# A change to a kernel

A Trainium2 kernel in raw Bass. Each change is traced through the code before it is run; then its result is given, and at the end why.

## The inputs

From the reference program:

~~~python
D_MODEL = 1024
BATCH = 1
SEQ = 256
DEPTH = 2
RET_HEADS = 4
RET_DK = 128
RET_DV = 128
RET_CHUNK = 128
ROPE_BASE = 10000.0
RET_QK_W = RET_HEADS * RET_DK
RET_V_W = RET_HEADS * RET_DV
POOL_WINDOWS = (2, 4, 8, 16)
POOL_GROUPS = 4
POOL_GROUP_DIM = 128
POOL_W = POOL_GROUPS * POOL_GROUP_DIM
SSM_HEADS = 16
SSM_HEAD_DIM = 64
SSM_INNER = SSM_HEADS * SSM_HEAD_DIM
SSM_GROUPS = 2
SSM_STATE = 128
SSM_CONV = 4
SSM_CHUNK = 128
SSM_XBC = SSM_INNER + 2 * SSM_GROUPS * SSM_STATE
FOX_HEADS = 4
FOX_HEAD_DIM = 128
FOX_BLOCK = 128
FOX_W = FOX_HEADS * FOX_HEAD_DIM
N_BRANCH = 4
D_FF = 2816
N_SUBLAYERS = 3
RMS_EPS = 1e-6
GN_EPS = 1e-5
IN_SIZES = (RET_QK_W, RET_QK_W, RET_V_W, RET_V_W, POOL_W, SSM_INNER, SSM_XBC, SSM_HEADS, FOX_W, FOX_W, FOX_W, FOX_HEADS, N_BRANCH * D_MODEL)
IN_WIDTH = 2 * RET_QK_W + 2 * RET_V_W + POOL_W + SSM_INNER + SSM_XBC + SSM_HEADS + 3 * FOX_W + FOX_HEADS + N_BRANCH * D_MODEL
F32 = jnp.float32
_drawn_inputs = setup_inputs
def setup_inputs(seed: int = 0) -> dict:
    key = jax.random.key(seed)
    ks = jax.random.split(key, 24)
    nrm = jax.random.normal
    L, D = DEPTH, D_MODEL
    dt0 = jnp.exp(jax.random.uniform(ks[15], (L, SSM_HEADS), minval=np.log(1e-3), maxval=np.log(1e-1)))
    return {
        "x": nrm(ks[0], (BATCH, SEQ, D), F32),
        "c": nrm(ks[1], (BATCH, D), F32),
        "w_ada": nrm(ks[2], (L, D, 3 * N_SUBLAYERS * D), F32) * D ** -0.5,
        "b_ada": nrm(ks[3], (L, 3 * N_SUBLAYERS * D), F32) * 0.01,
        "norm_pre": 1.0 + 0.05 * nrm(ks[4], (L, N_SUBLAYERS, D), F32),
        "norm_post": 1.0 + 0.05 * nrm(ks[5], (L, N_SUBLAYERS, D), F32),
        "w_ffn_in": nrm(ks[6], (L, 2, D, 2 * D_FF), F32) * D ** -0.5,
        "w_ffn_out": nrm(ks[7], (L, 2, D_FF, D), F32) * D_FF ** -0.5,
        "w_in": nrm(ks[8], (L, D, IN_WIDTH), F32) * D ** -0.5,
        "b_forget": 2.0 + 0.5 * nrm(ks[9], (L, FOX_HEADS), F32),
        "pool_w": nrm(ks[10], (L, POOL_GROUPS, POOL_GROUP_DIM, POOL_GROUP_DIM), F32) * POOL_GROUP_DIM ** -0.5,
        "pool_scale": 1.0 + 0.1 * nrm(ks[11], (L, POOL_W), F32),
        "conv_w": nrm(ks[12], (L, SSM_CONV, SSM_XBC), F32) * SSM_CONV ** -0.5,
        "conv_b": nrm(ks[13], (L, SSM_XBC), F32) * 0.01,
        "dt_bias": dt0 + jnp.log(-jnp.expm1(-dt0)),
        "a_log": jnp.log(jax.random.uniform(ks[14], (L, SSM_HEADS), minval=1.0, maxval=16.0)),
        "d_skip": 1.0 + 0.1 * nrm(ks[16], (L, SSM_HEADS), F32),
        "ssm_norm": 1.0 + 0.05 * nrm(ks[17], (L, SSM_INNER), F32),
        "w_ret_out": nrm(ks[18], (L, RET_V_W, D), F32) * RET_V_W ** -0.5,
        "w_pool_out": nrm(ks[19], (L, POOL_W, D), F32) * POOL_W ** -0.5,
        "w_ssm_out": nrm(ks[20], (L, SSM_INNER, D), F32) * SSM_INNER ** -0.5,
        "w_fox_out": nrm(ks[21], (L, FOX_W, D), F32) * FOX_W ** -0.5,
        "w_out": nrm(ks[22], (L, D, D), F32) * D ** -0.5,
    }
def setup_inputs(seed=0):
    import zlib
    import numpy as np
    out = dict(_drawn_inputs(seed))
    spreads = {}
    factors = {'conv_b': 8.0, 'd_skip': 3.166, 'ssm_norm': 3.044, 'b_ada': 2.692, 'pool_scale': 2.704}
    for name, (base, spread) in spreads.items():
        noise = np.random.default_rng([zlib.crc32(name.encode()), seed]).standard_normal(out[name].shape)
        drawn = base * np.exp(spread * noise) if base else spread * noise
        out[name] = __import__('jax').numpy.asarray(drawn.astype(out[name].dtype))
    for name, factor in factors.items():
        out[name] = (out[name] * factor).astype(out[name].dtype)
    return out
~~~

## The kernel

This version passes the check below. Parts that the changes do not touch are left out, as marked.

~~~python
from contextlib import ExitStack
import numpy as np
import concourse.bass as bass
from concourse import mybir
F32 = mybir.dt.float32
F32R = mybir.dt.float32r
I32 = mybir.dt.int32
ACT = mybir.ActivationFunctionType
ALU = mybir.AluOpType
AX_X = mybir.AxisListType.X
P = 128
D = 1024
T = 256
TT = T // P
KD = D // P
# ... lines 16 to 18 left out
HEADS = 4
SH = 16
SHD = 64
HALF = 512
# ... lines 23 to 28 stand in the diff
N_FFN = N_IN + KF
TAIL = 6
LAST = 3
N_RAW = 8
N_HI = 7
# ... lines 34 to 36 left out
MIX += [("xbc", C_XBC + HALF * j, 4, False) for j in range(3)]
MIX += [("fq", C_FQ + T * j, 2, False) for j in range(2)] + [("fk", C_FK + T * j, 2, False) for j in range(2)]
MIX += [("sz", C_SZ + T * j, 2, False) for j in range(4)]
for _b, _n in ((1, 2), (None, 0), (2, 4), (3, 2), (0, 2)):
    if _b is None:
        MIX += [("rq", C_RQ, 4, False), ("rk", C_RK, 4, False), ("rv", C_RV, 4, True), ("rg", C_RG, 4, True)]
        continue
    for _p in range(2):
        MIX += [("gate", C_GL + _b * D + _p * HALF, 4, True),
                (("ret", "pool", "ssm", "fox")[_b], _p * HALF, _n, True)]
MIX_AT = [sum(m[2] for m in MIX[:i]) for i in range(len(MIX))]
WOUT = MIX_AT[-1] + MIX[-1][2]
N_MIX = WOUT + KD
# ... lines 50 to 85 left out
BASE = [sum(COUNT[:s]) for s in range(SUBS + 1)]
CHUNKS = BASE[SUBS]
def is_dtff(g):
    s = max(i for i in range(SUBS) if BASE[i] <= g)
    return s % 3 == 1 and g - BASE[s] == at_unit("dtff")
def landings(g):
    s = max(i for i in range(SUBS) if BASE[i] <= g)
    return 2 if is_dtff(g) or s % 3 != 1 and g - BASE[s] < N_IN else 1
LANDED = [16 * sum(landings(h) for h in range(g % N_RAW, g + 1, N_RAW)) for g in range(CHUNKS)]
# ... lines 95 to 135 left out
V_SSMN, V_PSC, V_CB, V_CW, V_B20, V_ALOG, V_DSK = (0, 8, 12, 24, 72, 92, 108)
# ... lines 137 to 164 left out
        self.sem, self.per = sem, per
    def at(self, turn, n):
        return turn * self.per + n
class Order:
    def __init__(self, eng, sem):
        self.eng, self.sem, self.n = eng, sem, 0
# ... lines 171 to 202 left out
def build(nc, x_d, c_d, w_ada, b_ada, norm_pre, norm_post, w_ffn_in, w_ffn_out, w_in, pool_w, w_ret_out, w_pool_out,
          w_ssm_out, w_fox_out, w_out, vecs_d, consts_d, out_d):
    with ExitStack() as ctx:
        ctx.enter_context(nc.allow_non_contiguous_dma(reason="small per-layer vectors"))
        cursor = [(nc.sbuf_base + 255) // 256 * 256]
        def at(name, shape, dt, offset):
            return nc.alloc_sbuf_tensor_at(name, shape, dt, offset=offset)
# ... lines 210 to 221 left out
        X, _ = sb("x_res", [P, TT, D])
        Y, _ = sb("y_tok", [P, TT, D])
        HB, _ = sb("h_both", [P, KD, 2, T], F32R)
        HH, HL = HB[:, :, 0, :], HB[:, :, 1, :]
        RAW, raw_off = sb("w_raw", [P, N_RAW, D])
        WL = at("w_lo", [P, N_RAW, D], F32R, raw_off)
        WH, _ = sb("w_hi", [P, N_HI, D], F32R)
        KC, _ = sb("consts", [P, K_N])
        ACC, acc_off = sb("ada_acc", [P, 3 * D])
        ACCL = at("ada_acc_lo", [P, 3 * D], F32R, acc_off)
        SLAB, _ = sb("ada_slab", [P, 2, D])
        AROW, _ = sb("scale_row", [P, D])
        GROW, _ = sb("gate_row", [P, D])
        VECS, _ = sb("vectors", [P, DEPTH, V_N])
        SMALL, _ = sb("small_columns", [P, 24])
        CS, _ = sb("c_silu", [P, KD])
        ONE = SMALL[:, 0:2]
        ONER, _ = sb("one_rounded", [P, 1], F32R)
        SY = SMALL[:, 2:6]
        SX = SMALL[:, 6:10]
        NV, _ = sb("newton_v", [P, 8])
        NT, _ = sb("newton_t", [P, 8])
# ... lines 244 to 249 left out
        ZF = at("dt_by_feature", [P, T], F32, dg_off)
        AR = at("decay_rows", [P, T], F32R, dg_off)
        SEL, _ = sb("row_selector", [P, 20], F32R)
        RB = SMALL[:, 18:20]
        TB = SMALL[:, 20:22]
        RSTD, _ = sb("rstd", [P, 8])
        RSSM, _ = sb("rstd_ssm", [P, TT])
        Z20, _ = sb("z20", [P, 2, 20])
# ... lines 258 to 261 left out
        DTV, _ = sb("dt", [P, 2, 16])
        DA, _ = sb("da", [P, 2, 64])
        AEXP, _ = sb("a_exp", [P, 20])
        ACUM, _ = sb("a_cum", [P, 2, 20])
        VMEAN, _ = sb("ret_v_mean", [P, TT, HEADS])
        MX, _ = sb("fox_max", [P, 2, HEADS])
        SUM, _ = sb("fox_sum", [P, 2, HEADS])
        RIN, _ = sb("fox_rsum", [P, 2, HEADS])
# ... lines 270 to 276 left out
        AH, _ = wk("act_hi", [P, KF, T], F32R)
        AL, _ = wk("act_lo", [P, KF, T], F32R)
        GS, gs_off = wk("gate_silu", [P, 2, TT, T])
        JUNK = at("squares", [P, HALF], F32, gs_off)
        A32, _ = wk("act_full", [P, 2, TT, T])
        U32, _ = wk("up_sum", [P, TT, T])
        LOPART, _ = wk("gate_up_lo", [P, 4, T])
        cursor_work[0] = work
        PSLAB, _ = wk("ada_slab_first", [P, ADA_FIRST, D])
        cursor_work[0] = work
        SZ, _ = wk("z_silu", [P, 8, T])
# ... lines 288 to 293 left out
        FV, _ = wk("fox_v", [P, TT, HEADS * P])
# ... lines 295 to 300 left out
        RV = at("ret_v", [P, TT, HEADS * P], F32, pu_off)
        RG = at("ret_g", [P, TT, HEADS * P], F32, pw_off)
        RQ, rq_off = wk("ret_q", [P, HEADS, T])
        RK, rk_off = wk("ret_k", [P, HEADS, T])
# ... lines 305 to 310 stand in the diff
        YRT = at("ret_by_token", [P, TT, HEADS * P], F32, scr_off)
        RSQ = at("ret_squares", [P, TT, HEADS * P], F32, scr_off + HEADS * 384 * 4)
        SQS = at("squares_ssd", [P, 8, T], F32, xdt_off)
        CB = at("c_b_products", [P, 2, 384], F32, rk_off)
# ... lines 315 to 318 left out
        PS = ctx.enter_context(nc.psum_tensor("ps", [P, 8, HALF], F32))
# ... lines 320 to 327 left out
        def vec(l, a, n=1):
            return VECS[:, l, a:a + n]
# ... lines 330 to 333 left out
        ident = con(K_ID, P)
        one = ONE[:, 0:1]
        ones = one.to_broadcast([P, P])
        def part(n):
            return ACC[:, n * D:(n + 1) * D]
        landed = [sem(f"chunk_landed{s}") for s in range(N_RAW)]
        w_hi = sem("w_hi_split")
        w_lo = sem("w_lo_split")
# ... lines 342 to 394 left out
        zf_ok = Signal(sem("dt_by_feature_ready"), 1)
        zt_ps = Signal(sem("dt_by_token_in_psum"), 1)
# ... lines 397 to 472 left out
        def _(sp):
            def chunk(g):
# ... lines 475 to 478 left out
                if g >= N_RAW:
                    sp.wait_ge(w_used, g - N_RAW + 1)
                r = g % N_RAW
                raw = RAW[:, r, :]
                def load(dst, src):
                    sp.dma_start(dst, src).then_inc(landed[r], 16)
                if s % 3 != 1:
                    f = (s % 3) // 2
                    if c < N_IN:
                        u, q = unit_of(s, c)
                        for k in range(2):
                            rows = slice((2 * q + k) * P, (2 * q + k + 1) * P)
                            v = w_ffn_in[l, f, rows, :].rearrange("p (g n) -> p g n", g=2)
                            load(raw[:, k * HALF:(k + 1) * HALF].rearrange("p (g n) -> p g n", g=2),
                                 v[:, :, u * T:(u + 1) * T])
                    else:
                        k = c - N_IN
                        load(raw, w_ffn_out[l, f, k * P:(k + 1) * P, :])
                elif c >= WOUT:
                    k = c - WOUT
                    load(raw, w_out[l, k * P:(k + 1) * P, :])
                else:
# ... lines 501 to 507 stand in the diff
                    if MIX_OF[c] in HALVES:
                        load(raw.rearrange("p (k n) -> p k n", k=4),
                             w_in[l, 4 * j * P:(4 * j + 4) * P, col:col + T].rearrange("(k p) n -> p k n", p=P))
                        return
                    w = {"ret": w_ret_out, "pool": w_pool_out, "ssm": w_ssm_out, "fox": w_fox_out}.get(name, w_in)
                    load(raw.rearrange("p (k n) -> p k n", k=2),
                         w[l, 2 * j * P:(2 * j + 2) * P, col:col + HALF].rearrange("(k p) n -> p k n", p=P))
# ... lines 515 to 556 left out
            for g in range(8, N_RAW):
# ... lines 558 to 560 left out
            for s in range(SUBS):
                l = s // 3
                for c in range(COUNT[s]):
                    if c == 0:
                        post_row(s)
                    chunk(BASE[s] + c + N_RAW)
# ... lines 567 to 579 left out
            for tt in range(TT):
                for half in range(2):
                    cs = slice(half * HALF, (half + 1) * HALF)
# ... lines 583 to 586 left out
        def _(pe):
            mm = pe.matmul
            def weights(g):
                pe.wait_ge(w_lo_pool if splits_on_pool(g) else w_lo, LO_COUNT[g])
                return WH[:, g % N_HI, :], WL[:, g % N_RAW, :]
            def tok(tt):
                return slice(tt * P, (tt + 1) * P)
            def token_chunk(g, j, banks, hi, lo, kn, tts, lo_ready=None, ahead_of_last=None):
                parts = [(kk, tt) for kk in range(2) for tt in tts]
                if g < 3 * EARLY + 1 and lo_ready is not None:
                    pe.wait_ge(w_hi, g + 1)
                    wh = WH[:, g % N_HI, :]
# ... lines 599 to 601 left out
                    _, wl = weights(g)
# ... lines 603 to 611 left out
                wh, wl = weights(g)
# ... lines 613 to 631 left out
            def half_unit_chunk(g, j, banks, second_bank):
                wh, wl = weights(g)
# ... lines 634 to 645 left out
            def ffn_in(s, c):
# ... lines 647 to 649 left out
                if by_feature(s, u):
# ... lines 651 to 660 left out
                    wh, wl = weights(g)
# ... lines 662 to 693 left out
                token_chunk(g, q, unit_banks(s, u), HH, HL, KD, (0, 1), ready, ahead).then_inc(w_used, 1)
# ... lines 695 to 709 left out
            def first_tokens(s):
# ... lines 711 to 718 left out
                for j in (1, 2, 3):
                    wh = hi_of(j)
# ... lines 721 to 726 left out
                _, wl = weights(BASE[s] + 1)
# ... lines 728 to 734 left out
                wh, wl = weights(BASE[s])
# ... lines 736 to 739 left out
                wh, wl = weights(BASE[s] + 1)
# ... lines 741 to 750 left out
                for j in (2, 3):
                    wh = hi_of(j)
                    for k in (2 * j, 2 * j + 1):
                        first_product(1, k, HH, wh)
                    _, wl = weights(BASE[s] + j)
# ... lines 756 to 769 left out
            def out_chunks(s, c0, n, hi, lo, before):
                for k in range(n - TAIL):
                    before(k)
                    wh, wl = weights(BASE[s] + c0 + k)
# ... lines 774 to 777 left out
                for tt in range(TT):
                    for k in range(n - TAIL, n - LAST):
                        if tt == 0:
                            before(k)
                        wh, wl = weights(BASE[s] + c0 + k)
# ... lines 783 to 786 left out
                    for half in range(2):
                        for k in range(n - LAST, n):
# ... lines 789 to 792 left out
                            wh, wl = weights(BASE[s] + c0 + k)
# ... lines 794 to 821 left out
            def first_rows_of(q):
                out = PS[:, 7, :].rearrange("p (n c) -> p n c", n=2)
                slabs = PSLAB[:].rearrange("p (n k) c -> p n k c", n=2)
                for i, k in enumerate(on_pe(q)):
                    pe.wait_ge(ada_first[piece_of(q, k)], 32)
                    mm(out, CS[:, k:k + 1].to_broadcast([P, P]), slabs[:, :, k, q * QUARTER:(q + 1) * QUARTER], start=(i == 0),
# ... lines 828 to 831 left out
            def first_turn(q):
                for tt in range(TT):
# ... lines 834 to 837 left out
                    for k in range(2):
                        ins = pe.transpose(PS[:, 6, k * T + tt * P:k * T + (tt + 1) * P],
                                           Y[:, tt, (2 * q + k) * P:(2 * q + k + 1) * P], ident)
# ... lines 841 to 887 left out
            def decay_rows(h, out):
                return mm(out, SEL[:, h:h + 1].to_broadcast([P, P]), AR[:], start=True, stop=True)
            def merged_turn(layer, p):
                bank = 4 if p == 0 else 0
                for k in range(4):
                    for tt in range(TT):
                        col = (k % 2) * T + tt * P
                        ins = pe.transpose(PS[:, bank + k // 2, col:col + P],
                                           Y[:, tt, p * HALF + k * P:p * HALF + (k + 1) * P], ident)
                ins.then_inc(mt_ps.sem, 1)
            def mixer_core(layer, c):
# ... lines 899 to 905 stand in the diff
                        pe.wait_ge(small_landed, 16 * N_SMALL)
                    pe.wait_ge(g_ok.sem, g_ok.at(3 * layer + 1, 1))
                    pe.wait_ge(da_ok.sem, da_ok.at(layer, 1))
                    mm(PS[0:64, 6, 0:P], DA[:, 0, :], con(K_T0, P), start=True, stop=True)
# ... lines 910 to 912 left out
                if c == 24:
# ... lines 914 to 917 left out
                    for k in range(8):
                        for tt in range(TT):
                            col = tt * D + k * P
                            ins = pe.transpose(PS[:, 4 + col // 512, col % 512:col % 512 + P],
                                               XBC[:, k, tt * P:(tt + 1) * P], ident)
# ... lines 923 to 983 left out
                if c == 66:
                    pe.wait_ge(sstat_read.sem, sstat_read.at(layer, 1))
                    pe.wait_ge(fpn_ok.sem, fpn_ok.at(layer, 1))
                    for h in range(HEADS):
                        pe.transpose(PS[:, 4 + h, 0:P], SCR[:, 1, h, 0:P], ident)
                        pe.transpose(PS[:, 4 + h, P:T], SCR[:, 1, h, P:T], ident)
                        ins = pe.transpose(PS[:, 4 + h, T:384], SCR[:, 1, h, T:384], ident)
# ... lines 991 to 1002 left out
                if c == 75:
                    pe.wait_ge(rs_ok.sem, rs_ok.at(layer, 1))
                    pe.wait_ge(rvc_ok.sem, rvc_ok.at(layer, 1))
                    for h in range(HEADS):
                        hs = slice(h * P, (h + 1) * P)
# ... lines 1008 to 1011 left out
                if c == 82:
                    pe.wait_ge(yr32_ok.sem, yr32_ok.at(layer, 1))
                    for h in range(HEADS):
                        for tt in range(TT):
                            ins = pe.transpose(quad(6)[:, h, tt * P:(tt + 1) * P], YRT[:, tt, h * P:(h + 1) * P], ident)
# ... lines 1017 to 1030 left out
            def mixer(s):
# ... lines 1032 to 1037 left out
                for i, (name, col, n, by_token) in enumerate(MIX):
                    if name == "fv":
                        continue
                    pair = i % 2
                    for j in range(n):
                        c = MIX_AT[i] + j
# ... lines 1044 to 1055 stand in the diff
                        second_bank = None
                        if j == 0 and i in HALVES and freed[pair][0] is conv_ok:
                            _, count = freed[pair]
                            pe.wait_ge(conv_ok.sem, conv_ok.at(layer, count - 1))
                            def second_bank():
                                pe.wait_ge(conv_ok.sem, conv_ok.at(layer, count))
                        elif j == 0 and freed[pair] is not None:
                            sig, count = freed[pair]
                            pe.wait_ge(sig.sem, sig.at(layer, count))
                        if by_token:
                            hi, lo = HH, HL
# ... lines 1067 to 1071 left out
                            continue
                        if i in HALVES:
                            half_unit_chunk(g, j, 2 * pair, second_bank).then_inc(w_used, 1)
                            continue
                        wh, wl = weights(g)
                        for kk in range(2):
                            k = 2 * j + kk
                            for t in range(4):
                                out = PS[:, 2 * pair + t // 2, (t % 2) * T:(t % 2 + 1) * T]
                                cs = slice(kk * HALF + t * P, kk * HALF + (t + 1) * P)
                                mm(out, wh[:, cs], HH[:, k, :], start=(k == 0 and t % 2 == 0), stop=False)
                                mm(out, wh[:, cs], HL[:, k, :], start=False, stop=False)
                                ins = mm(out, wl[:, cs], HH[:, k, :], start=False, stop=(k == KD - 1 and t % 2 == 1))
# ... lines 1085 to 1109 left out
                out_chunks(s, WOUT, KD, YSH, YSL, before)
            pe.wait_ge(one_ok, 1)
            pe.wait_ge(c_ok, 1)
            def kept_busy(n):
                for i in range(n):
                    mm(PS[:, 5, :], ONER[:, 0:1].to_broadcast([P, P]), ONER[:, 0:1].to_broadcast([P, HALF]), start=True,
                       stop=True)
            pe.wait_ge(first_pre, 16)
            for half in range(2):
                ins = mm(PS[:, 2 + half, :], ONE[0:1, 0:1].to_broadcast([1, P]), AROW[0:1, half * HALF:(half + 1) * HALF],
# ... lines 1120 to 1134 left out
        def _(act):
            fn = act.activation
            state = {"next": 0}
            def split_to(g):
                while state["next"] <= min(g, CHUNKS - 1):
                    n = state["next"]
                    state["next"] += 1
# ... lines 1142 to 1148 stand in the diff
            def slabs_of(s, c):
                for t, i in ADA_ASKED.get((s, c), ()):
                    m = 24 * t + i - ADA_FIRST
                    act.wait_ge(ada_used.sem, ada_used.at(t, i - 1))
# ... lines 1153 to 1173 left out
            def x_square(b, tt):
                for half in range(2):
# ... lines 1176 to 1181 left out
                    cs = slice(half * HALF, (half + 1) * HALF)
# ... lines 1183 to 1197 left out
            def h_hi(b, n):
                tt, bank, k0, blocks = H_PARTS[n]
                act.wait_ge(t_ps, h_parts(b, n + 1))
                fn(HH[:, k0:k0 + blocks, tt * P:(tt + 1) * P],
                   PS[:, bank, 0:blocks * P].rearrange("p (k t) -> p k t", k=blocks), ACT.Copy).then_inc(hh_ok, 1)
            def first_h_hi(q):
                act.wait_ge(t_ps, h_parts(0, q + 1))
                fn(HH[:, 2 * q:2 * q + 2, :], PS[:, 6, :].rearrange("p (k t) -> p k t", k=2), ACT.Copy).then_inc(hh_ok, 1)
# ... lines 1206 to 1228 left out
            def acc_upper_part(n, t):
# ... lines 1230 to 1232 left out
                fn(ACCU[n][0:64, :], part(n)[64:128, :], ACT.Copy).then_inc(acc_act, 1)
            def acc_hi_part(n, t):
                if n == 2:
# ... lines 1236 to 1238 left out
                    fn(ACCH[n][:], part(n), ACT.Copy).then_inc(acc_act, 1)
                    return
                act.wait_ge(acc_dve, acc_steps(n, t) - 1)
                fn(ACCH[n][0:64, :], part(n)[0:64, :], ACT.Copy).then_inc(acc_act, 1)
            def shift_row(t, bank):
                act.wait_ge(sh_ps.sem, sh_ps.at(t - 1, 1))
                fn(SHROW[:].rearrange("p (b n) -> p b n", b=2), PS[:, bank:bank + 2, :], ACT.Copy).then_inc(sh_ok.sem, 1)
            def ffn(s):
                f = 2 * (s // 3) + (s % 3) // 2
                for c in range(N_FFN - TAIL):
                    g = BASE[s] + c
                    for u in ended_at(s, c, 1):
                        if by_feature(s, u):
# ... lines 1252 to 1255 left out
                            fn(LOPART[:], PS[:, b:b + 4, T:2 * T], ACT.Copy).then_inc(lo_copied.sem, 1)
                            act.wait_ge(sum_ok.sem, sum_ok.at(f - 1, summed(u) - 1))
                            fn(GS[:, u % 2, :, :], GS[:, u % 2, :, :], ACT.Silu).then_inc(gs_ok.sem, 1)
                            continue
# ... lines 1260 to 1266 left out
                    for u in ended_at(s, c, 2):
                        if by_feature(s, u):
                            act.wait_ge(a32_ok.sem, a32_ok.at(f, u + 1))
                            fn(AH[:, 2 * u:2 * u + 2, :], A32[:, u % 2, :, :], ACT.Copy).then_inc(ah_ok.sem, 1)
                    for u in ended_at(s, c, 3):
                        if by_feature(s, u):
                            continue
                        act.wait_ge(at_ps, turned(s, u))
                        fn(AH[:, 2 * u:2 * u + 2, :], PS[:, turned_in(s, u), :].rearrange("p (k t) -> p k t", k=2), ACT.Copy)\
# ... lines 1276 to 1293 left out
            def mixer(s):
                layer = s // 3
                n_gate, n_xbc = 0, 0
                for c in range(N_MIX - TAIL):
                    g = BASE[s] + c
                    ended = [i for i, m in enumerate(MIX) if MIX_AT[i] + m[2] == c]
                    if ended:
# ... lines 1301 to 1303 left out
                        both = PS[:, 2 * pair:2 * pair + 2, :]
                        tiles = quad(2 * pair)
                        if name == "fv":
                            done(g)
# ... lines 1308 to 1314 stand in the diff
                        if i in HALVES:
                            done(g)
                            fn(half_unit(i), PS[:, 2 * pair:2 * pair + 2, 0:T], ACT.Copy).then_inc(half_hi.sem, 1)
                        if name == "rv":
                            done(g)
                            fn(RV[:], both, ACT.Copy).then_inc(rv_ok.sem, 1)
# ... lines 1321 to 1323 left out
                        if name == "xbc":
                            done(g)
                            for t in range(4):
                                k = 4 * n_xbc + t
                                ins = fn(XBC[:, k, :], tiles[:, t, :], ACT.Identity, scale=vec(layer, V_CW + 36 + k),
                                         bias=vec(layer, V_CB + k))
# ... lines 1330 to 1332 left out
                        if name in ("rq", "rk"):
# ... lines 1334 to 1338 left out
                            fn(SWAP[0:64, :, :], PS[64:128, 2 * pair:2 * pair + 2, :].rearrange("p b (h i) -> p (b h) i", h=2),
                               ACT.Copy)
                            fn(SWAP[64:128, :, :], PS[0:64, 2 * pair:2 * pair + 2, :].rearrange("p b (h i) -> p (b h) i", h=2),
                               ACT.Copy).then_inc(swap_ok.sem, 1)
# ... lines 1343 to 1358 left out
                            act.wait_ge(conv_ok.sem, conv_ok.at(layer, 2 * n + 2))
                            fn(XBC[:, 4 * n:4 * n + 4, :], XBC[:, 4 * n:4 * n + 4, :], ACT.Silu).then_inc(xbc_ok.sem, 1)
                    if c == 1 and layer == 0:
                        act.wait_ge(ident_landed, 16)
# ... lines 1363 to 1368 stand in the diff
                        act.wait_ge(acum_ps.sem, acum_ps.at(layer, 1))
                        fn(AR[0:64, :], PS[0:64, 6, 0:T], ACT.Copy).then_inc(arh_ok.sem, 1)
                    if c == 9:
                        if layer == 0:
# ... lines 1373 to 1375 left out
                        fn(AEXP[:, 0:16], vec(layer, V_ALOG, 16), ACT.Exp).then_inc(aexp_ok.sem, 1)
                    if c == 29:
                        act.wait_ge(cb_ps.sem, cb_ps.at(layer, 1))
                        fn(CB[:], PS[:, 6:8, 0:384], ACT.Copy).then_inc(cb_ok.sem, 1)
                    if c == 30:
                        act.wait_ge(yp32_ok.sem, yp32_ok.at(layer, 1))
                        fn(YPH[:], SCF[0][:], ACT.Copy).then_inc(yph_ok.sem, 1)
# ... lines 1383 to 1389 left out
                    if c == 56:
                        act.wait_ge(fmx_ok.sem, fmx_ok.at(layer, 1))
                        for h in range(HEADS):
                            for it, cs in ((0, slice(0, P)), (1, slice(P, 384))):
# ... lines 1394 to 1396 left out
                    if c in (58, 59, 60, 62):
                        n = {58: 0, 59: 1, 60: 2, 62: 3}[c]
                        for k in (2 * n, 2 * n + 1):
                            ins = fn(YSH[:, k, :], SZ[:, k, :], ACT.Identity, scale=vec(layer, V_SSMN + k))
                        ins.then_inc(ysh_ok.sem, 1)
                    if c == 67:
                        act.wait_ge(fpt_ps.sem, fpt_ps.at(layer, 1))
                        fn(SCR[:, 0, :, :], PS[:, 4:8, 0:384], ACT.Copy).then_inc(fpt_ok.sem, 1)
                    if c == 69:
                        act.wait_ge(fo_ps.sem, fo_ps.at(layer, 1))
                        fn(YFH[:], quad(4), ACT.Copy).then_inc(yfh_ok.sem, 1)
# ... lines 1408 to 1410 left out
                    if c == 83:
                        act.wait_ge(rturn_ps.sem, rturn_ps.at(layer, 1))
                        fn(YRH[:], quad(6), ACT.Copy).then_inc(yrh_ok.sem, 1)
# ... lines 1414 to 1432 left out
            def merged_hi(layer, p):
                act.wait_ge(mt_ps.sem, mt_ps.at(layer, p + 1))
                fn(YSH[:, 4 * p:4 * p + 4, :], quad(4 if p == 0 else 0), ACT.Copy).then_inc(mh_ok.sem, 1)
            act.wait_ge(one_ok, 1)
            fn(RSSM[:, 0:1], one, ACT.Silu)
            fn(ONER[:], one, ACT.Copy)
# ... lines 1439 to 1453 left out
        def _(dve):
            chain = Order(dve, dve_order)
            state = {"next": 0}
            def split_to(g):
                while state["next"] <= min(g, CHUNKS - 1):
                    n = state["next"]
                    state["next"] += 1
# ... lines 1461 to 1467 stand in the diff
                dve.wait_ge(w_used, g)
            def ada_step(t, i):
                n, k = PARTS[i // 8], i % 8
                m = 24 * t + i
# ... lines 1472 to 1478 left out
                dve.scalar_tensor_tensor(part(n), slab, CS[:, k:k + 1], part(n), ALU.mult, ALU.add)\
                    .then_inc(ada_used.sem, 1)
            def first_steps(q):
                cs = slice(q * QUARTER, (q + 1) * QUARTER)
# ... lines 1483 to 1487 left out
                for m in range(*first_steps_of(q)):
# ... lines 1489 to 1492 left out
                    dve.scalar_tensor_tensor(acc, slabs[:, :, k, cs], CS[:, k:k + 1], acc, ALU.mult, ALU.add)\
# ... lines 1494 to 1499 left out
            def first_h_full(q):
                cs = slice(q * QUARTER, (q + 1) * QUARTER)
# ... lines 1502 to 1506 left out
                for tt in range(TT):
                    ins = dve.scalar_tensor_tensor(Y[:, tt, cs], PS[:, 7, QUARTER:2 * QUARTER], 1.0, Y[:, tt, cs], ALU.add,
                                                   ALU.mult)
                    scaled_at.append(chain.mark(ins))
                for tt in range(TT):
                    chain.need(scaled_at[tt])
                    dve.tensor_tensor(Y[:, tt, cs], Y[:, tt, cs], PS[:, 7, 0:QUARTER], ALU.add)\
# ... lines 1514 to 1516 left out
            def first_h_lo(q):
                dve.wait_ge(hh_ok, h_parts(0, q + 1))
                dve.tensor_tensor(HL[:, 2 * q:2 * q + 2, :], PS[:, 6, :].rearrange("p (k t) -> p k t", k=2),
                                  HH[:, 2 * q:2 * q + 2, :], ALU.subtract).then_inc(hl_ok.sem, 1)
            def scale_row(t, bank):
# ... lines 1522 to 1524 left out
                dve.scalar_tensor_tensor(row, PS[:, bank:bank + 2, :], 1.0, row, ALU.add, ALU.mult).then_inc(a_ok.sem, 1)
# ... lines 1526 to 1531 left out
            def negative_half(tt, sums):
                nh = NH[:, tt:tt + 1]
                chain(dve.tensor_scalar(nh, sums[:, 2 * tt:2 * tt + 1], -0.5 / D, -0.5 * RMS_EPS, ALU.mult, ALU.add))
            def whole_sum(tt, sums):
                nh = NH[:, tt:tt + 1]
                chain(dve.scalar_tensor_tensor(nh, sums[:, 2 * tt + 1:2 * tt + 2], -0.5 / D, nh, ALU.mult, ALU.add))
            def refined(tt, offset):
                nh, r, t = NH[:, tt:tt + 1], RT[:, tt:tt + 1], TB[:, tt:tt + 1]
                chain(dve.scalar_tensor_tensor(t, r, nh, r, ALU.mult, ALU.mult))
                chain(dve.scalar_tensor_tensor(RB[:, tt:tt + 1], t, offset, r, ALU.add, ALU.mult))
# ... lines 1542 to 1626 left out
            def acc_fold(n, t):
                dve.wait_ge(acc_act, acc_steps(n, t) - 1)
                low = part(n)[0:64, :]
                dve.tensor_tensor(low, low, ACCU[n][0:64, :], ALU.add).then_inc(acc_dve, 1)
# ... lines 1631 to 1636 left out
            def ffn(s):
                f = 2 * (s // 3) + (s % 3) // 2
                places = ada_places(s)
                for c in range(N_FFN - TAIL):
                    g = BASE[s] + c
                    for u in ended_at(s, c, 1):
                        done(g)
                        if by_feature(s, u):
# ... lines 1645 to 1648 left out
                            dve.tensor_tensor(U32[:], PS[:, b + 2:b + 4, 0:T], LOPART[:, 2:4, :], ALU.add).then_inc(sum_ok.sem, 1)
# ... lines 1650 to 1714 left out
            def merge(layer, i, n_mul):
                out = Y[:, :, MIX[i][1]:MIX[i][1] + HALF]
                dve.wait_ge(gmul_ok.sem, gmul_ok.at(layer, n_mul))
                dve.tensor_tensor(out, out, GATE[:], ALU.add).then_inc((last_merged if n_mul == 6 else merged).sem, 1)
# ... lines 1719 to 1731 left out
            def rotate(layer, n):
# ... lines 1733 to 1735 left out
                dve.tensor_tensor(dst[:], dst[:], SWAP[:], ALU.add).then_inc(rot_ok.sem, 1)
            def squares_summed(layer):
# ... lines 1738 to 1740 left out
                dve.tensor_tensor(SQS[:, 0, :], SQS[:, 0, :], SQS[:, 1, :], ALU.add).then_inc(ssq_ok.sem, 1)
# ... lines 1742 to 1745 left out
            def newton(src, v, r, t, scale, eps, layer, read=None):
                ins = dve.tensor_scalar(v, src, scale, eps, ALU.mult, ALU.add)
                if read is None:
# ... lines 1749 to 1752 left out
                chain(dve.tensor_scalar(r.bitcast(I32), v.bitcast(I32), -0.5, float(0x5f3759df), ALU.mult, ALU.add))
                for it in range(3):
                    chain(dve.scalar_tensor_tensor(t, r, -0.5, r, ALU.mult, ALU.mult))
                    chain(dve.scalar_tensor_tensor(t, t, 1.0, v, ALU.mult, ALU.mult))
                    ins = dve.scalar_tensor_tensor(r, t, 1.5, r, ALU.add, ALU.mult)
# ... lines 1758 to 1760 left out
            def mixer(s):
# ... lines 1762 to 1764 left out
                for c in range(N_MIX - TAIL):
                    g = BASE[s] + c
                    ended = [i for i, m in enumerate(MIX) if MIX_AT[i] + m[2] == c]
                    if ended:
# ... lines 1769 to 1774 left out
                        if i in HALVES:
                            dve.wait_ge(half_hi.sem, half_hi.at(layer, HALVES.index(i) + 1))
                            dve.tensor_tensor(half_unit(i), half_unit(i), PS[:, 2 * pair:2 * pair + 2, T:2 * T], ALU.add)\
                                .then_inc(half_ok.sem, 1)
                        if name == "xbc":
                            for b in range(2):
                                dve.wait_ge(tap0_ok.sem, tap0_ok.at(layer, 2 * n_xbc + b + 1))
                                last = {}
                                for back in (1, 2, 3):
                                    for t in (2 * b, 2 * b + 1):
# ... lines 1785 to 1787 left out
                                        ins = dve.scalar_tensor_tensor(
                                            XBC[:, k, back:T], tiles[:, t, 0:T - back], vec(layer, V_CW + 12 * (3 - back) + k),
                                            XBC[:, k, back:T], ALU.mult, ALU.add)
# ... lines 1791 to 1794 left out
                        if name in ("rq", "rk"):
# ... lines 1796 to 1798 left out
                            cos = con(K_COS, T).unsqueeze(1).to_broadcast([P, HEADS, T])
# ... lines 1800 to 1817 left out
                        ada_step(t, i)
                    if c == 3:
                        gate_row(s)
                    if c == 8:
# ... lines 1822 to 1829 stand in the diff
                        dve.wait_ge(e_ok.sem, e_ok.at(layer, 1))
                        chain(dve.tensor_scalar(S20[:], E20[:], 2.0, None, ALU.add))
                        chain(dve.reciprocal(S20[:], S20[:]))
                        chain(dve.tensor_tensor(S20[:], S20[:], E20[:], ALU.mult))
                        chain(dve.tensor_tensor(Q20[:], S20[:], S20[:], ALU.mult))
                        chain(dve.tensor_scalar(R20[:], Q20[:], 1.0 / 15, None, ALU.mult))
                        for odd in (13, 11, 9, 7, 5, 3):
                            chain(dve.scalar_tensor_tensor(R20[:], R20[:], 1.0 / odd, Q20[:], ALU.add, ALU.mult))
                        chain(dve.scalar_tensor_tensor(R20[:], R20[:], 1.0, S20[:], ALU.add, ALU.mult))
                        chain(dve.tensor_scalar(R20[:], R20[:], 2.0, None, ALU.mult))
                        chain(dve.scalar_tensor_tensor(R20[:], Z20[:], 0.0, R20[:], ALU.min, ALU.subtract))
                        chain(dve.tensor_scalar(DTV[:], R20[:, :, 0:16], -1.0, None, ALU.mult))
                        dve.wait_ge(aexp_ok.sem, aexp_ok.at(layer, 1))
                        for first in (0, 32):
                            ins = dve.tensor_tensor(DA[:, :, first:first + 20], R20[:],
                                                    AEXP[:].unsqueeze(1).to_broadcast([P, 2, 20]), ALU.mult)
# ... lines 1846 to 1859 left out
                    if c == 25:
                        dve.wait_ge(xst_ps.sem, xst_ps.at(layer, 1))
                        for tt in range(TT):
                            ins = dve.tensor_tensor(
                                XDT[:, tt, :].rearrange("p (h d) -> p h d", h=SH),
                                PS[:, 4 + 2 * tt:6 + 2 * tt, :].rearrange("p b (h d) -> p (b h) d", d=SHD),
                                DTV[:, tt, :].unsqueeze(2).to_broadcast([P, SH, SHD]), ALU.mult)
                        ins.then_inc(xdt_ok.sem, 1)
                    if c == 29:
                        dve.wait_ge(pmix_ps.sem, pmix_ps.at(layer, 1))
                        for gg in range(HEADS):
                            ins = dve.tensor_scalar(SCF[0][:, gg, :], quad(4)[:, gg, :], vec(layer, V_PSC + gg), None, ALU.mult)
# ... lines 1872 to 1875 left out
                    for q in range(4):
                        sc = SCR[:, q % 2]
                        if c == 31 + 4 * q:
# ... lines 1879 to 1883 left out
                            for h4 in range(4):
                                h = 4 * q + h4
                                dve.scalar_tensor_tensor(sc[:, h4, 0:T], quad(4)[:, h4, :], ACUM[:, 0, h:h + 1],
                                                         con(K_NEGT, T), ALU.subtract, ALU.add)
                                ins = dve.scalar_tensor_tensor(sc[:, h4, T:384], quad(4)[:, h4, P:T], ACUM[:, 1, h:h + 1],
                                                               con(K_NEGT, P), ALU.subtract, ALU.add)
# ... lines 1890 to 1892 left out
                        if c == 39 + 4 * q:
                            dve.wait_ge(yq_ps.sem, yq_ps.at(layer, q + 1))
                            for j in range(2):
                                t = 2 * q + j
                                ins = dve.scalar_tensor_tensor(XBC[:, t, :], XBC[:, t, :], vec(layer, V_DSK + t),
                                                               PS[:, 7, j * T:(j + 1) * T], ALU.mult, ALU.add)
                            ins.then_inc(ydx_ok.sem, 1)
                            ssd_gate(layer, q)
                    if c == 47:
                        dve.wait_ge(fab_ps.sem, fab_ps.at(layer, 1))
                        dve.wait_ge(yq_ps.sem, yq_ps.at(layer, 3))
                        negf = con(K_NEGF, P).unsqueeze(1).to_broadcast([P, HEADS, P])
                        zneg = con(K_ZERO, T).unsqueeze(1).to_broadcast([P, HEADS, T])
# ... lines 1906 to 1927 left out
                    if c == 63:
                        dve.wait_ge(sstat_ps.sem, sstat_ps.at(layer, 1))
                        newton(PS[:, 4:6, 0:1], NV[:, 0:2].unsqueeze(2), RSSM[:].unsqueeze(2), NT[:, 0:2].unsqueeze(2),
                               1.0 / D, RMS_EPS, layer, sstat_read).then_inc(srstd_ok.sem, 1)
                    if c == 64:
                        dve.wait_ge(ysh_ok.sem, ysh_ok.at(layer, 4))
                        dve.wait_ge(sstat_ps.sem, sstat_ps.at(layer, 1))
                        for k in range(8):
                            ins = dve.scalar_tensor_tensor(YSL[:, k, :], SZ[:, k, :], vec(layer, V_SSMN + k), YSH[:, k, :],
# ... lines 1937 to 1946 left out
                    if c == 67:
                        dve.wait_ge(rv_ok.sem, rv_ok.at(layer, 1))
                        rv = RV[:].rearrange("p t (h d) -> p t h d", h=HEADS)
                        chain(dve.tensor_reduce(VMEAN[:], rv, AX_X, ALU.add))
                        chain(dve.tensor_scalar(VMEAN[:], VMEAN[:], -1.0 / P, None, ALU.mult))
                        dve.tensor_tensor(rv, rv, VMEAN[:].unsqueeze(3).to_broadcast([P, TT, HEADS, P]), ALU.add)\
                            .then_inc(rvc_ok.sem, 1)
                    if c == 77:
# ... lines 1955 to 1959 left out
                        chain(dve.tensor_reduce(NV[:], RSQ[:].rearrange("p t (h d) -> p (t h) d", d=P), AX_X, ALU.add))
                        chain(newton(NV[:], NV[:], RSTD[:], NT[:], 1.0 / P, GN_EPS, layer))
                        dve.tensor_tensor(yr, yr, RSTD[:].unsqueeze(2).to_broadcast([P, TT * HEADS, P]), ALU.mult)\
# ... lines 1963 to 2003 left out
        @block.gpsimd
        def _(pool):
            chain = Order(pool, pool_order)
            def split(g):
# ... lines 2008 to 2014 stand in the diff
                pool.memset(part(n), 0.0).then_inc(acc_zero.sem, 1)
            def cleared(s):
                if s + 1 == SUBS:
                    return
# ... lines 2019 to 2033 left out
            def pool_windows(layer):
                W2 = SCF[1]
                pool.wait_ge(pu_ok.sem, pu_ok.at(layer, 1))
                def widen(dst, src, g0, w):
                    pool.tensor_tensor(dst[:, g0:HEADS, w:T], src[:, g0:HEADS, w:T], src[:, g0:HEADS, 0:T - w], ALU.add)
# ... lines 2039 to 2086 left out
~~~

## The check

Each version is built for the chip and then run in the instruction-level simulator with its race detector on. The run must end, and the outputs must be finite and agree with the reference within bounds. A version can fail by a data race, a semaphore race, a deadlock, NaN or inf, wrong values, a read of memory that it has not written, or a refusal by the build. The simulator fills memory that was never written with NaN and refuses most reads of bytes that still belong to an earlier tile.

## Change 1, to the kernel above

~~~diff
--- before.py
+++ after.py
@@ -23,6 +23,7 @@
 RMS_EPS = 1e-6
 GN_EPS = 1e-5
 NEG = -1e30
+DTW = 32
 SUBS = 3 * DEPTH
 UNITS = KF // 2
 N_IN = 4 * UNITS
@@ -305,6 +306,7 @@
         YRH = at("y_ret_hi", [P, HEADS, T], F32R, rq_off)
         YRL = at("y_ret_lo", [P, HEADS, T], F32R, rk_off)
         GATE, gate_off = wk("gate", [P, TT, HALF])
+        DTR = at("dt_weights_full", [P, KD * DTW], F32, gate_off + HALF * 4)
         SWAP = at("rotary_swap", [P, HEADS, T], F32, gate_off)
         SCR, scr_off = wk("scratch", [P, 2, HEADS, 384])
         SCF = [at(f"scratch_t{b}", [P, HEADS, T], F32, scr_off + b * HEADS * 384 * 4) for b in range(2)]
@@ -501,7 +503,7 @@
                     name, col, _, _ = MIX[MIX_OF[c]]
                     j = c - MIX_AT[MIX_OF[c]]
                     if name == "dtff":
-                        v = raw[:, 0:KD * 20].rearrange("p (k n) -> p k n", k=KD)
+                        v = raw[:, 0:KD * DTW].rearrange("p (k n) -> p k n", k=KD)
                         load(v[:, :, 0:16], w_in[l, :, C_DT:C_DT + 16].rearrange("(k p) n -> p k n", p=P))
                         load(v[:, :, 16:20], w_in[l, :, C_FF:C_FF + 4].rearrange("(k p) n -> p k n", p=P))
                         return
@@ -899,7 +901,8 @@
                 if c == 7:
                     pe.wait_ge(zf_ok.sem, zf_ok.at(layer, 1))
                     for tt in range(TT):
-                        ins = pe.transpose(PS[:, 3, tt * 20:(tt + 1) * 20], ZF[0:20, tok(tt)], ident[0:20, 0:20])
+                        ins = pe.transpose(PS[:, 3, tt * 4 * DTW:(tt + 1) * 4 * DTW], ZF[0:4 * DTW, tok(tt)],
+                                           ident[0:4 * DTW, 0:4 * DTW])
                     ins.then_inc(zt_ps.sem, 1)
                 if c == 16:
                     if layer == 0:
@@ -1044,12 +1047,13 @@
                         g = BASE[s] + c
                         mixer_core(layer, c)
                         if name == "dtff":
-                            wh, wl = weights(g)
+                            weights(g)
                             for k in range(KD):
-                                cs = slice(20 * k, 20 * k + 20)
-                                mm(PS[0:20, 2, 0:T], wh[:, cs], HH[:, k, :], start=(k == 0), stop=False)
-                                mm(PS[0:20, 2, 0:T], wh[:, cs], HL[:, k, :], start=False, stop=False)
-                                ins = mm(PS[0:20, 2, 0:T], wl[:, cs], HH[:, k, :], start=False, stop=(k == KD - 1))
+                                cs = slice(DTW * k, DTW * (k + 1))
+                                strip = slice(DTW * (k % 4), DTW * (k % 4 + 1))
+                                for h in (HH, HL):
+                                    ins = mm(PS[strip, 2, 0:T], DTR[:, cs], h[:, k, :].bitcast(F32),
+                                             start=(k < 4 and h is HH), stop=(k >= 4 and h is HL))
                             ins.then_inc(w_used, 1)
                             freed[pair] = (z_ok, 1)
                             continue
@@ -1142,7 +1146,7 @@
                     act.wait_ge(landed[n % N_RAW], LANDED[n])
                     if n >= N_HI:
                         act.wait_ge(w_used, n - N_HI + 1)
-                    width = KD * 20 if is_dtff(n) else D
+                    width = KD * DTW if is_dtff(n) else D
                     fn(WH[:, n % N_HI, 0:width], RAW[:, n % N_RAW, 0:width], ACT.Copy).then_inc(w_hi, 1)
             def done(g):
                 act.wait_ge(w_used, g)
@@ -1308,7 +1312,7 @@
                             fn(FV[:], PS[:, 6:8, :], ACT.Copy).then_inc(fv_ok.sem, 1)
                         if name == "dtff":
                             done(g)
-                            fn(ZF[0:20, :], PS[0:20, 2, 0:T], ACT.Copy).then_inc(zf_ok.sem, 1)
+                            fn(ZF[0:4 * DTW, :], PS[0:4 * DTW, 2, 0:T], ACT.Copy).then_inc(zf_ok.sem, 1)
                         if name == "pu":
                             done(g)
                             fn(PU[:], tiles, ACT.Copy).then_inc(pu_ok.sem, 1)
@@ -1363,6 +1367,8 @@
                         fn(SEL[0:32, :], ident[0:32, 0:20], ACT.Copy)
                         fn(SEL[32:64, :], ident[32:64, 32:52], ACT.Copy)
                         fn(SEL[64:128, :], ident[64:128, 0:20], ACT.Copy)
+                    if c == 8:
+                        act.wait_ge(zt_ps.sem, zt_ps.at(layer, 1))
                         fn(AR[64:128, :].rearrange("p (a n) -> p a n", a=4), ident[64:128, 0:64].unsqueeze(1).to_broadcast([64, 4, 64]),
                            ACT.Copy)
                     if c == 17:
@@ -1461,7 +1467,10 @@
                     if splits_on_pool(n):
                         continue
                     dve.wait_ge(w_hi, n + 1)
-                    width = KD * 20 if is_dtff(n) else D
+                    width = KD * DTW if is_dtff(n) else D
+                    if is_dtff(n):
+                        dve.tensor_copy(DTR[:], RAW[:, n % N_RAW, 0:width]).then_inc(w_lo, 1)
+                        continue
                     dve.tensor_tensor(WL[:, n % N_RAW, 0:width], RAW[:, n % N_RAW, 0:width], WH[:, n % N_HI, 0:width],
                                       ALU.subtract).then_inc(w_lo, 1)
             def done(g):
@@ -1822,8 +1831,11 @@
                         dve.wait_ge(zt_ps.sem, zt_ps.at(layer, 1))
                         if layer == 0:
                             dve.wait_ge(small_landed, 16 * N_SMALL)
-                        chain(dve.tensor_tensor(Z20[:], PS[:, 3, 0:40].rearrange("p (t n) -> p t n", t=2),
-                                                vec(layer, V_B20, 20).unsqueeze(1).to_broadcast([P, 2, 20]), ALU.add))
+                        z = PS[:, 3, 0:8 * DTW].rearrange("p (t n) -> p t n", t=2)
+                        chain(dve.tensor_tensor(Z20[:], z[:, :, 0:20], vec(layer, V_B20, 20).unsqueeze(1).to_broadcast([P, 2, 20]),
+                                                ALU.add))
+                        for strip in (1, 2, 3):
+                            chain(dve.tensor_tensor(Z20[:], z[:, :, strip * DTW:strip * DTW + 20], Z20[:], ALU.add))
                         chain(dve.tensor_scalar(Z20[:, :, 0:16], Z20[:, :, 0:16], -1.0, None, ALU.mult))
                         dve.scalar_tensor_tensor(E20[:], Z20[:], -1.0, Z20[:], ALU.mult, ALU.max).then_inc(z_ok.sem, 1)
                     if c == 10:
@@ -2008,7 +2020,7 @@
                 if g >= CHUNKS:
                     return
                 pool.wait_ge(w_hi, g + 1)
-                width = KD * 20 if is_dtff(g) else D
+                width = KD * DTW if is_dtff(g) else D
                 pool.tensor_tensor(WL[:, g % N_RAW, 0:width], RAW[:, g % N_RAW, 0:width], WH[:, g % N_HI, 0:width],
                                    ALU.subtract).then_inc(w_lo_pool, 1)
             def zero(t, n):
~~~

### Trace

**Step 1. Hunks in order.**
- `DTW = 32`: new constant.
- `DTR`: 256 F32 per partition (1024 bytes) at `gate_off + 2048`, inside `GATE` and `SWAP`.
- SP: the dtff load spaces its eight k groups 32 columns apart in the `RAW` slot, still filling 20 of each.
- PE, c == 7: the two transposes go from 20 rows to 128 and fill bank 3, columns 0:256.
- PE, dtff: 16 matmuls from `DTR` into four 32-partition strips of bank 2.
- ACT: `WH` width becomes 256; the `ZF` copy covers 128 partitions; the `AR[64:128]` fill moves from c == 1 of layer 0 to c == 8 of each layer, behind `zt_ps`.
- DVE: the dtff split becomes a copy to `DTR`; `Z20` adds four strips.
- Pool: width only.

**Step 2. The unfilled columns.** The loads write `v[:, :, 0:16]` and `v[:, :, 16:20]`; columns 20 to 31 of each group are not loaded. ACT copies `RAW[:, n % N_RAW, 0:256]` and DVE copies the same range. Are those bytes ever written? `WL` lies at `raw_off`, so they hold the low part of chunk g-8, an FFN chunk early in the mixer, split at full width D. They are finite, not virgin.

Is the read ordered after that old write? SP waits `w_used >= g - 7`, which follows PE's use of g-8; PE had waited `w_lo` or `w_lo_pool` for it. ACT then waits `LANDED[n]` and DVE waits `w_hi >= n + 1`. The chain is complete whichever engine split g-8. `landings` still gives 2 and both loads are still issued, so the landed counts hold.

**Step 3. Handing DTR to PE.** DVE runs `dve.tensor_copy(DTR[:], RAW[...]).then_inc(w_lo, 1)`: 256 F32 to 256 F32, one increment, as the subtract gave. PE calls `weights(g)` and so waits `LO_COUNT[g]`. PE's `w_used` increment follows on its last matmul, so the slot is reloaded only after DVE's read.

Could Pool be the splitter of this chunk? `if splits_on_pool(n): continue` stands ahead of the copy, and Pool would then write only `WL`, leaving `DTR` unwritten. The body of `splits_on_pool` is left out. The printed lines neither show that nor exclude it.

**Step 4. Whose bytes does DTR take?** DVE splits ahead, so the copy may run while the preceding FFN still works. The FFN tiles with KF = 22: `AH` 22528 and `AL` 22528 reach 45056; `GS` 49152; `A32` 53248; `U32` 55296; `LOPART` 59392 bytes from the work start. `gate_off` depends on mixer tiles partly left out, so the overlap cannot be settled here. The offset of half a gate into `GATE` would put `DTR` exactly at 59392 if `GATE` starts at 57344, but that start is not printed. `PSLAB` is used only in the first conditioning pass.

Against the mixer's own users: `GATE` and `SWAP` come with units after dtff. The printed `SWAP` copies belong to `rq` and `rk`, late in `MIX`, whose PSUM inputs follow many later chunks on PE, which runs matmuls in order. The dtff reads of `DTR` are long complete. In layer 1 the old `GATE` users precede a whole FFN sublayer.

**Step 5. The strip matmuls.** Trips: k = 0 writes partitions 0:32, HH with start=True, then HL accumulating. k = 3 writes 96:128, HH again with start=True. k = 4 returns to 0:32, start False, and its HL has stop True. k = 7 ends on 96:128 and carries `w_used`. Does strip 1's start erase strip 0's sum? The Trainium skill's PSUM page makes a first matmul clear the bank only on the quadrants it writes, so each strip has its own state. It also allows different column tiles in one bank at disjoint partitions.

Operands: stationary [128, 32] F32, moving [128, 256] F32 after `bitcast`, output [32, 256]. Types match, and 256 fits a bank. Is a start at 96 legal? The TensorE page lists 0/32/64/96 as tile positions. `h is HH` compares the same Python object taken from the tuple, so the flags come out as listed. HL was already read by the old dtff code, under the same waits.

Arithmetic: DTR holds the full weight, so W·HH + W·HL replaces the three-term form with nothing lost.

**Step 6. Bank 2 now in all quadrants, bank 3 to column 256.** The old code touched quadrant 0 of bank 2. Could an older reader of the other quadrants remain? The waits at the start of `mixer` are left out; the printed readers of banks 2 and 3 take all 128 partitions, the `SWAP` copies in two halves on ACT with partitions 0:64 last, so an order for quadrant 0 is an order for the rest. Afterwards `freed[pair] = (z_ok, 1)` holds the pair until DVE's last step, which follows ACT's read of bank 2 through `zf_ok` and `zt_ps`.

**Step 7. ZF against AR.** Both sit at `dg_off`. ACT now writes all 128 partitions of `ZF`, wiping the constant in `AR[64:128]`. Is it restored before a decay read? At c == 8 ACT waits `zt_ps.at(layer, 1)` = layer + 1, which the second transpose raises, so `ZF` has been read; then the fill runs, in both layers. At c == 17 ACT writes `AR[0:64]` and raises `arh_ok`, later on the same queue. The fill comes before that, and `SEL[64:128]` holds ident rows 64 and up in columns 0:20, zeros, so the fill need only be finite.

Can the new wait lock up? PE reaches c == 7 after `zf_ok`, which ACT raises at dtff's end, before c == 8. PE's chunks through c = 6 need splits; the exact lookahead call on ACT is left out, but DVE already made the same `zt_ps` wait at c == 8. No cycle is visible.

In layer 1, `ZF` overwrites `AR` that layer 0's `decay_rows` read; `done(g)` covers those through PE's order.

**Step 8. The sum on DVE.** Transpose tt writes columns 128·tt to 128·tt+127, and `z` is 2 by 128. Slices 0:20, 32:52, 64:84 and 96:116 pick real rows of the four strips; the finite padding is skipped. In each instruction one input is PSUM and the other SBUF (`vec` or `Z20`), as the PSUM page requires. Each in-place add is wrapped in `chain`, so the next reader sees it. `E20` follows and raises `z_ok`. Transposing 128 rows puts the padding in columns of its own, which those slices skip.

**Step 9. Weighing.** No printed line leads to a fault. The riskiest access is the early write of `DTR` beside live FFN tiles; its address rests on unprinted allocations, while its handoff closes with `.then_inc(w_lo, 1)` and `weights(g)`. The `ZF` overwrite closes with the wait on `zt_ps` at c == 8. If something fails, overlap with an FFN tile (a race) is likeliest, then an unwritten `DTR` if Pool owns the chunk, then a build objection to partition 96. The forecast is a pass.

Verdict before the run: it passes the check (chance of passing: 69 in 100).

### Result

The version read memory that it had not written, or went out of bounds.

~~~text
RuntimeError: Attempt to read data for sbuf tensor w_raw_52 (id: 9) accessed memory that's potentially conflicting with
  - w_lo_53 (line 210, 
~~~

## Trying a fix

The message's `w_raw_52` (id: 9) is the tensor read; `w_lo_53`, allocated at line 210 (`alloc_sbuf_tensor_at` in `at`), owns some of its bytes; the rest is cut. `WL` lies at `raw_off`. The split of chunk g-8 wrote that slot's `WL` over width D. The changed load line spaces groups by 32 but fills only 20 columns, so columns 20:32 of every group stay `WL` bytes. ACT's copy and DVE's `tensor_copy` read all 256. Step 2 called those bytes finite, which does not make them `RAW`'s. Keeping `RAW` packed at 160 loaded columns mends the ACT and DVE reads together; spacing then happens in the copy to `DTR`. PE reads `DTR`'s padding too, so DVE must write it, or the same fault returns there.

~~~diff
--- before.py
+++ after.py
@@ -504,5 +504,5 @@
                     j = c - MIX_AT[MIX_OF[c]]
                     if name == "dtff":
-                        v = raw[:, 0:KD * DTW].rearrange("p (k n) -> p k n", k=KD)
+                        v = raw[:, 0:KD * 20].rearrange("p (k n) -> p k n", k=KD)
                         load(v[:, :, 0:16], w_in[l, :, C_DT:C_DT + 16].rearrange("(k p) n -> p k n", p=P))
                         load(v[:, :, 16:20], w_in[l, :, C_FF:C_FF + 4].rearrange("(k p) n -> p k n", p=P))
@@ -1147,5 +1147,5 @@
                     if n >= N_HI:
                         act.wait_ge(w_used, n - N_HI + 1)
-                    width = KD * DTW if is_dtff(n) else D
+                    width = KD * 20 if is_dtff(n) else D
                     fn(WH[:, n % N_HI, 0:width], RAW[:, n % N_RAW, 0:width], ACT.Copy).then_inc(w_hi, 1)
             def done(g):
@@ -1468,7 +1468,10 @@
                         continue
                     dve.wait_ge(w_hi, n + 1)
-                    width = KD * DTW if is_dtff(n) else D
+                    width = KD * 20 if is_dtff(n) else D
                     if is_dtff(n):
-                        dve.tensor_copy(DTR[:], RAW[:, n % N_RAW, 0:width]).then_inc(w_lo, 1)
+                        dtr = DTR[:].rearrange("p (k n) -> p k n", k=KD)
+                        dve.memset(dtr[:, :, 20:DTW], 0.0)
+                        dve.tensor_copy(dtr[:, :, 0:20], RAW[:, n % N_RAW, 0:width].rearrange("p (k n) -> p k n", k=KD))\
+                            .then_inc(w_lo, 1)
                         continue
                     dve.tensor_tensor(WL[:, n % N_RAW, 0:width], RAW[:, n % N_RAW, 0:width], WH[:, n % N_HI, 0:width],
@@ -2021,5 +2024,5 @@
                     return
                 pool.wait_ge(w_hi, g + 1)
-                width = KD * DTW if is_dtff(g) else D
+                width = KD * 20 if is_dtff(g) else D
                 pool.tensor_tensor(WL[:, g % N_RAW, 0:width], RAW[:, g % N_RAW, 0:width], WH[:, g % N_HI, 0:width],
                                    ALU.subtract).then_inc(w_lo_pool, 1)
~~~

Every read of the dtff slot now stays in the 160 columns that two loads fill. The memset and the copy write disjoint parts of all 256 `DTR` columns, in DVE queue order, and the copy still gives one `w_lo` increment, so no count changes. The padding products become zero. Still open are the early write of `DTR` beside FFN tiles at unprinted addresses, and `splits_on_pool` possibly giving the chunk to Pool. Both look unlikely, so a pass is favoured. Chance of passing: 80 in 100.

The patched version passed the check.

The run confirms that packed loads with 160-column reads and a fully written `DTR` pass; the patched version was not run on a chip. It cures the fault, since the stale columns are no longer read. The spaced layout in `RAW` is given up and one `memset` added; strided 20-column reads on ACT and DVE would be another place. No run tested the Pool width or the `memset` alone.

## Why change 1 failed

The rule comes from the check above: most reads of bytes that still belong to an earlier tile are refused, finite or not, and the reads of `RAW` here are among them. Before the change the two loads filled columns 0:160 of the slot and every split read just those, so the 160 columns were all written as `RAW` after `WL`'s last write.

A chip has no such ownership. It would read stale low parts into rows 20 to 31 of each strip. The `Z20` slices skip those rows, so finite leftovers do no harm by the code. Only the checker objects; not run on a chip.

The trace in hindsight. Step 2 asked the right question and closed it wrongly. It ended on "They are finite, not virgin" and on a complete semaphore chain, assuming that ordered, finite bytes may be read. The printed widths, 256 read against 160 loaded, sufficed.

Step 4 left the overlap of `DTR` with the FFN tiles open, and rightly so. Its FFN sum is right on the printed tiles.

Step 3's doubt about Pool as splitter was no fault in the checked run: the patched version keeps the same `splits_on_pool` skip, writes `DTR` on DVE alone, and passes. Step 9's "No printed line leads to a fault" is false: the loads and the wider reads are printed. It ranked an overlap, an unwritten `DTR` and partition 96 as the risks and left out the actual one.

To carry over. When a change widens a read of a buffer that shares its address with another tensor, count the columns written under the reading name since the other name last wrote them; being ordered and finite is not enough for this checker.
